# A change to a kernel

A Trainium2 kernel in raw Bass. Each change is traced through the code before it is run; then its result is given, and at the end why.

## The inputs

From the reference program:

~~~python
D_MODEL = 1024
BATCH = 1
SEQ = 1024
DEPTH = 1
DEC_BATCH = 8
DEC_SEQ = 1
PAST_LEN = 1024
PAGE_SIZE = 128
HEAD_DIM = 64
NSA_HEADS = 8
CMP_BLOCK = 32
SEL_BLOCK = 64
TOP_N = 16
WINDOW = 512
DIFF_HEADS = 4
DIFF_KV_HEADS = 2
DIFF_GROUP = DIFF_HEADS // DIFF_KV_HEADS
DIFF_VDIM = 2 * HEAD_DIM
NSA_WIDTH = NSA_HEADS * HEAD_DIM
DIFF_WIDTH = DIFF_HEADS * DIFF_VDIM
D_FF = ((8 * D_MODEL + 3 * 256 - 1) // (3 * 256)) * 256
Q_BLOCK = 128
CACHE_SIZES = (HEAD_DIM, HEAD_DIM, HEAD_DIM, HEAD_DIM, DIFF_KV_HEADS * 2 * HEAD_DIM, DIFF_KV_HEADS * DIFF_VDIM)
CACHE_W = sum(CACHE_SIZES)
WIN_W = 2 * HEAD_DIM
IN_SIZES = (NSA_WIDTH, CACHE_W, WIN_W, 3 * NSA_HEADS, DIFF_HEADS * 2 * HEAD_DIM, 2 * D_MODEL)
IN_W = sum(IN_SIZES)
FORCE_SCORE = 1e9
NEG_INF = -1e30
EPS = 1e-6
kernel_name = 'nsa_diffattn_gated_merge_step'
~~~

The reference program's inputs, by name, type and shape:

~~~text
x_prompt: float32 [1, 1024, 1024]
x_sample: float32 [8, 1, 1024]
cache_kv: float32 [1, 80, 128, 768]
state_win_kv: float32 [1, 8, 512, 128]
page_table: int32 [8, 8]
c_prompt: float32 [1, 1024]
c_sample: float32 [8, 1024]
w_ada: float32 [1, 1024, 6144]
b_ada: float32 [1, 6144]
norm1_g: float32 [1, 1024]
norm2_g: float32 [1, 1024]
w_in: float32 [1, 1024, 3992]
nsa_q_norm: float32 [1, 64]
nsa_k_norm: float32 [1, 3, 64]
nsa_cmp_wk: float32 [1, 32]
nsa_cmp_wv: float32 [1, 32]
nsa_cmp_pe: float32 [1, 32, 64]
diff_q_norm: float32 [1, 64]
diff_k_norm: float32 [1, 64]
diff_lambda: float32 [1, 4, 64]
diff_subln: float32 [1, 128]
w_br_nsa: float32 [1, 512, 1024]
w_br_diff: float32 [1, 512, 1024]
w_out: float32 [1, 1024, 1024]
w_ffn_in: float32 [1, 1024, 5632]
w_ffn_out: float32 [1, 2816, 1024]
~~~

## The kernel

This version passes the check below. Parts that the changes do not touch are left out, as marked.

~~~python
from contextlib import ExitStack
import numpy as np
import concourse.bass as bass
from concourse import mybir
F32 = mybir.dt.float32
F32R = mybir.dt.float32r
I32 = mybir.dt.int32
ALU = mybir.AluOpType
ACT = mybir.ActivationFunctionType
AX = mybir.AxisListType
ds = bass.ds
P = 128
D = 1024
KD = D // P
SEQ = 1024
TT = SEQ // P
NDEC = 8
NTOK = SEQ + NDEC
# ... lines 19 to 55 left out
    def sb(self, name, shape, dt=F32, side=None):
        return self.stack.enter_context(self.nc.sbuf_tensor(f"{self.tag}_{name}", shape, dt, side=side or self.side))
    def ps(self, name, shape, dt=F32):
        return self.stack.enter_context(self.nc.psum_tensor(f"{self.tag}_{name}", shape, dt))
    def sem(self, name):
        self.sems.append(self.nc.alloc_semaphore(f"{self.tag}_{name}"))
        return self.sems[-1]
    def pool_sem(self, name):
        return self.nc.alloc_semaphore(f"{self.tag}_{name}")
def f32(ap):
    return ap.bitcast(F32)
def modulation_and_h(nc, io, g):
    ZC = 486
    NZ = ZW // ZC
    with Scope(nc, "mod") as s:
# ... lines 71 to 87 left out
        c_in, w_in, x_in, xs_in = s.sem("c_in"), [s.sem(f"w_in{i}") for i in range(3)], [s.pool_sem(f"x_in{t}") for t in range(TT)], s.pool_sem("xs_in")
# ... lines 89 to 99 left out
        with nc.Block() as block:
            @block.sync
            def _(sp):
                sp.dma_start(c9[0:NDEC, :], io["c_sample"]).then_inc(c_in, 16)
                sp.dma_start(c9[NDEC:NC9, :], io["c_prompt"]).then_inc(c_in, 16)
                sp.dma_start(mod[:], io["b_ada"].broadcast_to([NC9, 6 * D])).then_inc(c_in, 16)
                sp.dma_start(gains[0:8, :], io["norm1_g"][0].rearrange("(k p) -> k p", p=P)).then_inc(c_in, 16)
                sp.dma_start(gains[8:16, :], io["norm2_g"][0].rearrange("(k p) -> k p", p=P)).then_inc(c_in, 16)
# ... lines 108 to 124 left out
            def _(act):
                act.wait_ge(c_in, 80)
# ... lines 127 to 195 left out
            def _(dve):
# ... lines 197 to 201 left out
                dve.wait_ge(c_in, 80)
# ... lines 203 to 205 left out
                for n in range(NMOD):
# ... lines 207 to 224 left out
                    for u in units(n):
# ... lines 226 to 231 left out
                        dve.tensor_tensor(lo, hf[u % 2][:], f32(hi), ALU.subtract).then_inc(h_split, 1)
                    if n == FIRST:
# ... lines 234 to 239 left out
                        dve.tensor_copy(g.hT_hi[:, :, SEQ:NTOK], hs[:]).then_inc(coef, 1)
                        dve.wait_ge(coef, 4)
                        dve.tensor_tensor(g.hT_lo[:, :, SEQ:NTOK], hs[:], f32(g.hT_hi[:, :, SEQ:NTOK]), ALU.subtract).then_inc(coef, 1)
# ... lines 243 to 248 left out
def project_token_major(nc, io, g, a):
    NM6 = ZW // ZCH
    ORDER = Z_ORDER
    g.tsel = a.sb("tsel", [P, SEQ])
    g.twin = a.sb("twin", [P, WINDOW + P])
    g.tcmp = a.sb("tcmp", [P, TT * 32])
# ... lines 255 to 257 left out
    with Scope(nc, "z") as s:
# ... lines 259 to 262 left out
        iot = s.sb("iot", [P, SEQ], I32)
# ... lines 264 to 271 left out
        turns = {u: i for i, u in enumerate((n, t) for n, t in units if n in closing)}
        with nc.Block() as block:
            @block.sync
            def _(sp):
                for n, c in enumerate(ORDER):
# ... lines 277 to 285 left out
            def _(pool):
# ... lines 287 to 298 left out
                table(g.tsel[:], SEQ, [[1, SEQ]], P - SEQ)
                keep(g.tsel[:], NEG, [[-1, SEQ]], SEQ - P, 1, 1)
# ... lines 301 to 303 left out
                table(g.tcmp[:], TT * 32, [[-P, TT], [32, 32]], 31)
                keep(g.tcmp[:].rearrange("p (t n) -> p t n", t=TT), NEG, [[P, TT], [-32, 32]], -31, 1, 4)
# ... lines 306 to 315 left out
            def _(act):
                for u, (n, t) in enumerate(units):
                    c = ORDER[n]
                    act.wait_ge(acc_full, u + 1)
                    act.activation(g.z[:, t, c * ZCH:(c + 1) * ZCH], acc[u % 6][:, 0:ZCH], ACT.Copy).then_inc(z_done, 1)
# ... lines 321 to 336 left out
            def _(dve):
# ... lines 338 to 342 left out
                def split(n):
# ... lines 344 to 351 left out
                    dve.tensor_tensor(wlo[j], raw, f32(whi[j]), ALU.subtract).then_inc(w_lo, 1)
                    dve.wait_ge(w_lo, n)
                    dve.sem_inc(raw_free, 1)
# ... lines 355 to 384 left out
            def _(pe):
                for u, (n, t) in enumerate(units):
# ... lines 387 to 392 left out
                    for k in range(KD):
                        for q, (x, b) in enumerate(((g.hT_hi, whi), (g.hT_lo, whi), (g.hT_hi, wlo))):
# ... lines 395 to 404 left out
def prepare_keys(nc, io, g, a):
    g.kkd = a.sb("kkd", [P, 4 * SEQ], F32R)
    g.kk = [a.sb(f"kk{i}", [P, SEQ], F32R) for i in range(2)]
    g.kk += [g.kkd[:, i * SEQ:(i + 1) * SEQ] for i in range(4)]
    g.kkc = a.sb("kkc", [P, 32], F32R)
    g.vcb = a.sb("vcb", [P, 4, HD])
    with Scope(nc, "keys") as s:
# ... lines 412 to 419 left out
        pk = [s.ps(f"pk{i}", [P, SEQ]) for i in range(2)]
# ... lines 421 to 423 left out
        with nc.Block() as block:
            @block.scalar
            def _(act):
# ... lines 427 to 430 left out
                for i in range(6):
                    act.wait_ge(kt, i + 1)
                    act.activation(g.kk[i][:], pk[i % 2][:], ACT.Copy).then_inc(khi, 1)
            @block.tensor
            def _(pe):
                pe.wait_ge(cp, 1)
                for v in range(2):
                    for t in range(TT):
                        rhs = ckp[:, t, :] if v == 0 else g.z[:, t, C_CV:C_SK]
                        mm = pe.matmul(pcmp[:, v, :], g.wcmp[:, v, 28 - 4 * t:60 - 4 * t], rhs,
                                       start=(t == 0), stop=(t == TT - 1))
                    mm.then_inc(cs, 1)
                for i in range(6):
                    pe.wait_ge(kd, i + 1)
                    if i >= 2:
                        pe.wait_ge(klo, i - 1)
                    for t in range(TT):
                        mm = pe.transpose(pk[i % 2][:, t * P:(t + 1) * P], kdup[i % 2][:, t].rearrange("p a b -> p (a b)"), g.ident[:])
                    mm.then_inc(kt, 1)
                pe.wait_ge(kd, 7)
                pe.transpose(pkc[:], kcd[:].rearrange("p a b -> p (a b)"), g.ident[0:32, 0:32]).then_inc(kt, 1)
            def low(dve, i):
                dve.wait_ge(khi, i + 1)
                dve.tensor_tensor(g.kk[i][HD:P, :], pk[i % 2][HD:P, :], f32(g.kk[i][HD:P, :]), ALU.subtract).then_inc(klo, 1)
            @block.vector
            def _(dve):
                dve.tensor_tensor(ckp[:], g.z[:, 0:TT, C_CK:C_CV], g.pe4[:].unsqueeze(1).broadcast_to([P, TT, HD]), ALU.add).then_inc(cp, 1)
                dve.memset(g.vcb[:], 0.0).then_inc(qs, 1)
                dve.wait_ge(qs, 1)
                dve.wait_ge(cs, 2)
                for h in range(4):
                    dve.tensor_copy(g.vcb[32 * h:32 * h + 32, h, :], pcmp[:, 1, :]).then_inc(qs, 1)
                dve.tensor_copy(kc[:], pcmp[:, 0, :]).then_inc(cs, 1)
                dve.wait_ge(gat, 1)
                dve.tensor_scalar(kcs[:], kcs[:], 1.0 / HD, EPS, ALU.mult, ALU.add).then_inc(cs, 1)
                for i, (c, slot, gain) in enumerate(KEYS):
                    if i >= 1:
                        dve.wait_ge(kd, i)
                    dve.tensor_tensor(knorm[:], g.z[:, 0:TT, c:c + HD],
                                      rs[:, 0:TT, slot:slot + 1].broadcast_to([P, TT, HD]), ALU.mult).then_inc(kn, 1)
                    dve.wait_ge(kn, i + 1)
                    if i >= 2:
                        dve.wait_ge(kt, i - 1)
                    gk = g.gain[:, gain + 1, :]
                    dve.tensor_tensor(kdup[i % 2][:], knorm[:].unsqueeze(2).broadcast_to([P, TT, 2, HD]),
                                      gk.unsqueeze(1).unsqueeze(1).broadcast_to([P, TT, 2, HD]), ALU.mult).then_inc(kd, 1)
                    if i >= 1:
                        low(dve, i - 1)
                low(dve, 5)
                dve.wait_ge(gat, 2)
                dve.reciprocal(kcs[:], kcs[:]).then_inc(cs, 1)
                dve.wait_ge(cs, 5)
                dve.tensor_scalar(kc[:], kc[:], kcs[:, 0:1], None, ALU.mult).then_inc(cs, 1)
                dve.wait_ge(cs, 6)
                dve.tensor_tensor(kcd[:], kc[:].unsqueeze(1).broadcast_to([32, 2, HD]),
                                  g.gain[0:32, 1:2, :].broadcast_to([32, 2, HD]), ALU.mult).then_inc(kd, 1)
                dve.wait_ge(kt, 7)
                dve.tensor_copy(g.kkc[:], pkc[:]).then_inc(cs, 1)
                dve.wait_ge(cs, 7)
                dve.tensor_tensor(g.kkc[HD:P, :], pkc[HD:P, :], f32(g.kkc[HD:P, :]), ALU.subtract).then_inc(cs, 1)
def key_chunks(n):
    return [(c, min(n, c + 512)) for c in range(0, n, 512)]
def nsa_attention(nc, io, g):
    TILES = [7, 0, 6, 1, 5, 2, 4, 3]
    NU = 2 * TT
    head_units = [(k, i, 0, 0, (i + 1) * P) if b == 0 else (k, i, 1, max(0, i - 4) * P, (i + 1) * P)
                  for k, i in enumerate(TILES) for b in range(2)]
    units = [(h, *x) for h in range(NH) for x in head_units]
    UT = len(units)
    LAG = 3
    Q_AT, T_AT, V_AT = 10, 4, 5
    items = []
    for u, x in enumerate(units):
        h, at = x[0], u % NU
        if u == 0:
            items.append(("queries", 0))
        if at == 0:
            items.append(("compressed", h))
        if at == T_AT:
            items.append(("turned", h))
        if at == V_AT:
            items.append(("blocks", h))
# ... lines 513 to 520 stand in the diff
    VCOL = (C_SV, C_WV)
    with Scope(nc, "nsa") as s:
        qd = s.sb("qd", [P, TT, 2, HD])
        qhi = [s.sb(f"qhi{i}", [P, SEQ], F32R) for i in range(2)]
        qlo = [s.sb(f"qlo{i}", [P, SEQ], F32R) for i in range(2)]
        prob = [s.sb(f"prob{i}", [P, SEQ]) for i in range(4)]
        probT = [s.sb(f"probT{i}", [P, TT, P]) for i in range(2)]
        nmax = s.sb("nmax", [P, NU])
        total = s.sb("total", [P, NU])
        share = s.sb("share", [P, 2, 2])
        scmp = s.sb("scmp", [P, TT, 32])
        cm = s.sb("cm", [P, TT])
        cs = s.sb("cs", [P, TT])
        pcT = s.sb("pcT", [P, 2, P])
        sc = [s.ps(f"sc{i}", [P, SEQ]) for i in range(2)]
# ... lines 536 to 542 stand in the diff
        c_step, c_exp, c_ev, c_add = (s.sem(n) for n in ("c_step", "c_exp", "c_ev", "c_add"))
        NC = 8
        with nc.Block() as block:
            @block.sync
            def _(sp):
                sp.wait_ge(g.rows_out, 32)
            @block.gpsimd
            def _(pool):
                for h in range(NH):
                    if h:
                        pool.wait_ge(q_ps, h)
                    for d in range(2):
                        pool.tensor_copy(qd[:, :, d, :], g.z[:, 0:TT, C_QN + h * HD:C_QN + (h + 1) * HD]).then_inc(q_dup, 1)
            @block.tensor
            def _(pe):
                def score(slot, c0, h, i, k0, k1, keys):
                    for a, b in key_chunks(k1 - k0):
                        for n, q in enumerate((qhi[h % 2], qlo[h % 2])):
                            mm = pe.matmul(sc[slot][:, c0 + a:c0 + b], q[:, i * P:(i + 1) * P], keys[:, k0 + a:k0 + b],
                                           start=(n == 0), stop=(n == 1))
                    return mm
                def transpose_probs(v):
                    nt = (units[v][5] - units[v][4]) // P
                    pe.wait_ge(p_full, v + 1)
                    for gr in range(groups[v]):
                        if gr == 0:
                            if v:
                                pe.wait_ge(tp_act, v)
                        elif second[v]:
                            pe.wait_ge(tp_dve, second[v])
                        for q in range(4 * gr, min(nt, 4 * gr + 4)):
                            mm = pe.transpose(tp[gr][:, (q - 4 * gr) * P:(q - 4 * gr + 1) * P],
                                              prob[v % 4][:, q * P:(q + 1) * P], g.ident[:])
                        mm.then_inc(tp_full, 1)
                def values(v):
                    h, k, i, b, k0, k1 = units[v]
                    nt = (k1 - k0) // P
                    if b == 0 and v >= 4:
                        pe.wait_ge(o_free, v // 2 - 1)
                    pe.wait_ge(tp_act, v + 1)
                    for gr in range(groups[v]):
                        if gr:
                            pe.wait_ge(tp_dve, second[v] + 1)
                        for q in range(4 * gr, min(nt, 4 * gr + 4)):
# ... lines 587 to 603 stand in the diff
                    if kind == "turned":
                        pe.wait_ge(c_step, x * NC + NC)
                        for half in range(2):
                            mm = pe.transpose(sc[slot][:, half * P:(half + 1) * P],
                                              scmp[:, 4 * half:4 * half + 4, :].rearrange("p t n -> p (t n)"), g.ident[:])
                        mm.then_inc(sc_full, 1)
                    if kind == "blocks":
                        pe.wait_ge(c_ev, x + 1)
                        for half in range(2):
                            mm = pe.matmul(sc[slot][:, half * 4 * HD:(half + 1) * 4 * HD], pcT[:, half, :],
                                           g.vcb[:].rearrange("p a b -> p (a b)"), start=True, stop=True)
                        mm.then_inc(sc_full, 1)
                    if kind == "unit":
                        h, k, i, b, k0, k1 = units[x]
                        score(slot, 0, h, i, k0, k1, g.kk[b]).then_inc(sc_full, 1)
                        if x >= LAG:
                            transpose_probs(x - LAG)
                        if x >= LAG + 1:
                            values(x - LAG - 1)
                for x in range(UT, UT + LAG + 1):
                    if x < UT + LAG:
                        transpose_probs(x - LAG)
                    values(x - LAG - 1)
            @block.scalar
            def _(act):
                def evacuate(v):
                    nt = (units[v][5] - units[v][4]) // P
                    n = min(4, nt)
                    act.wait_ge(tp_full, turned_up_to[v] + 1)
                    if v >= 2:
                        act.wait_ge(pv_done, v - 1)
                    act.activation(probT[v % 2][:, 0:n, :].rearrange("p a b -> p (a b)"), tp[0][:, 0:n * P],
                                   ACT.Copy).then_inc(tp_act, 1)
# ... lines 637 to 643 stand in the diff
                            evacuate(x - LAG)
                        act.wait_ge(biased, x + 1)
                        act.activation(prob[x % 4][:, 0:k1 - k0], prob[x % 4][:, 0:k1 - k0], ACT.Exp, bias=nmax[:, x % NU:x % NU + 1],
                                       scale=-1.0, accum_out=total[:, x % NU:x % NU + 1]).then_inc(p_full, 1)
                        if x % NU == 0:
                            act.wait_ge(c_step, h * NC + 2)
                            act.activation(scmp[:], scmp[:], ACT.Exp).then_inc(c_exp, 1)
                for v in range(UT - LAG, UT):
                    evacuate(v)
            @block.vector
            def _(dve):
                def finish(v):
                    h, k, i, b, k0, k1 = units[v]
                    f, at = v // 2, v % NU - 1
                    dve.wait_ge(pv_done, v + 1)
                    r = share[:, f % 2, :]
                    dve.reciprocal(r, total[:, at:at + 2]).then_inc(shares, 1)
                    dve.wait_ge(shares, 2 * f + 1)
                    dve.tensor_tensor(r, r, g.G[:, i, h * 3 + 1:h * 3 + 3], ALU.mult).then_inc(shares, 1)
                    dve.wait_ge(shares, 2 * f + 2)
                    o = g.z[:, i, C_QN + h * HD:C_QN + (h + 1) * HD]
                    dve.wait_ge(c_add, h + 1)
                    dve.scalar_tensor_tensor(out=o, in0=out[f % 2][:, 0, 0:HD], scalar=share[:, f % 2, 0:1], in1=o,
                                             op0=ALU.mult, op1=ALU.add).then_inc(o_step, 1)
                    dve.wait_ge(o_step, f + 1)
                    dve.scalar_tensor_tensor(out=o, in0=out[f % 2][:, 1, 0:HD], scalar=share[:, f % 2, 1:2], in1=o,
                                             op0=ALU.mult, op1=ALU.add).then_inc(o_free, 1)
                def compressed(h, at):
                    def step(ins, k):
                        ins.then_inc(c_step, 1)
                        dve.wait_ge(c_step, h * NC + k)
                    all32 = lambda a: a[:].unsqueeze(2).broadcast_to([P, TT, 32])
                    if at == 0:
                        step(dve.tensor_reduce(cm[:], scmp[:], AX.X, ALU.max), 1)
                        dve.tensor_tensor(scmp[:], scmp[:], all32(cm), ALU.subtract).then_inc(c_step, 1)
                    if at == 1:
                        dve.wait_ge(c_exp, h + 1)
                        step(dve.tensor_tensor(scmp[:], scmp[:], g.seen[:].rearrange("p (t n) -> p t n", t=TT), ALU.mult), 3)
                        step(dve.tensor_reduce(cs[:], scmp[:], AX.X, ALU.add), 4)
                    if at == 2:
                        step(dve.tensor_scalar(cm[:], cs[:], 1e-30, None, ALU.max), 5)
                        step(dve.reciprocal(cs[:], cm[:]), 6)
                        step(dve.tensor_tensor(cs[:], cs[:], g.G[:, 0:TT, h * 3:h * 3 + 1].rearrange("p t a -> p (t a)"), ALU.mult), 7)
                        dve.tensor_tensor(scmp[:], scmp[:], all32(cs), ALU.mult).then_inc(c_step, 1)
                def second_half(v):
                    nt = (units[v][5] - units[v][4]) // P
                    dve.wait_ge(tp_full, turned_up_to[v] + 2)
                    if v >= 2:
                        dve.wait_ge(pv_done, v - 1)
                    dve.tensor_copy(probT[v % 2][:, 4:nt, :].rearrange("p a b -> p (a b)"),
                                    tp[1][:, 0:(nt - 4) * P]).then_inc(tp_dve, 1)
                def halve_slopes(t):
                    dve.tensor_scalar(t[:], t[:], 0.5, None, ALU.mult).then_inc(tab, 1)
# ... lines 697 to 723 stand in the diff
                        table = g.tsel if b == 0 else g.twin
                        dve.wait_ge(sc_full, scored[n])
                        if x >= 4:
# ... lines 727 to 734 stand in the diff
                        v = x - LAG - 2
                        if v >= 0 and units[v][3] == 1:
                            finish(v)
                for x in range(UT, UT + LAG + 2):
                    if x < UT + LAG and groups[x - LAG] == 2:
                        second_half(x - LAG)
                    v = x - LAG - 2
                    if units[v][3] == 1:
                        finish(v)
                halve_slopes(g.tsel)
def diff_attention(nc, io, g):
    NU = 2 * TT
    groups = [(i + 4) // 4 for i in range(TT)]
    second = np.cumsum([0] + [n - 1 for n in groups]).tolist()
    NG2 = second[TT]
    NT = TT + NG2
    with Scope(nc, "dif") as s:
        qd = s.sb("qd", [P, TT, 2, 2, HD])
        qhi = [s.sb(f"qhi{m}", [P, SEQ], F32R) for m in range(2)]
        qlo = [s.sb(f"qlo{m}", [P, SEQ], F32R) for m in range(2)]
        prob = [s.sb(f"prob{i}", [P, SEQ]) for i in range(6)]
        probT = [s.sb(f"probT{i}", [P, TT, P]) for i in range(2)]
        nmax = s.sb("nmax", [P, NU])
        total = s.sb("total", [P, NU])
        share = s.sb("share", [P, TT, 2])
        factor = s.sb("factor", [P, 2])
        oss = g.oss
        junk = [s.sb(f"junk{i}", [P, P]) for i in range(2)]
        sc = [s.ps(f"sc{i}", [P, SEQ]) for i in range(2)]
        tp = [s.ps(f"tp{i}", [P, 512]) for i in range(2)]
        out = [s.ps(f"out{i}", [P, P]) for i in range(2)]
        q_dup, q_ps, q_hi, q_lo = s.sem("q_dup"), s.sem("q_ps"), s.sem("q_hi"), s.sem("q_lo")
        sc_full, sc_free = s.sem("sc_full"), s.sem("sc_free")
        tab, biased, p_full = s.sem("tab"), s.sem("biased"), s.sem("p_full")
        joined, shares = s.sem("joined"), s.sem("shares")
        tp_full, tp_act, tp_dve = s.sem("tp_full"), s.sem("tp_act"), s.sem("tp_dve")
        turn = s.sem("turn")
        pv_done, o_free, o_step = s.sem("pv_done"), s.sem("o_free"), s.sem("o_step")
        o_mean, o_root, o_inv, o_norm = s.sem("o_mean"), s.sem("o_root"), s.sem("o_inv"), s.sem("o_norm")
        def normalise_head(eng, j):
            o = g.z[:, :, C_QD + j * 2 * HD:C_QD + (j + 1) * 2 * HD]
            eng.wait_ge(o_inv, 1 if j < NDH - 1 else 2)
            eng.tensor_tensor(o, o, oss[:, :, j:j + 1].broadcast_to([P, TT, 2 * HD]), ALU.mult).then_inc(o_norm, 1)
            eng.wait_ge(o_norm, 2 * j + 1)
            eng.tensor_tensor(o, o, g.subln[:].unsqueeze(1).broadcast_to([P, TT, 2 * HD]), ALU.mult).then_inc(o_norm, 1)
        with nc.Block() as block:
            @block.gpsimd
            def _(pool):
                for j in range(NDH):
                    pool.wait_ge(q_ps, j * 2 + 1)
                    for m in range(2):
                        for d in range(2):
                            c = C_QD + (2 * j + m) * HD
                            pool.tensor_copy(qd[:, :, m, d, :], g.z[:, 0:TT, c:c + HD]).then_inc(q_dup, 1)
                pool.wait_ge(q_ps, NDH * 2 + 1)
                pool.sem_inc(q_dup, 4)
                for j in range(NDH - 1):
                    normalise_head(pool, j)
            @block.tensor
            def _(pe):
                pe.sem_inc(pv_done, 2)
                pe.sem_inc(q_ps, 1)
                def transpose_queries(j):
                    pe.wait_ge(q_dup, j * 4 + 4)
                    for m in range(2):
                        pe.wait_ge(sc_free, j * (NU + 2) + m + 1)
                        for t in range(TT):
                            mm = pe.transpose(sc[m][:, t * P:(t + 1) * P], qd[:, t, m].rearrange("p a b -> p (a b)"), g.ident[:])
                        mm.then_inc(q_ps, 1)
                def transpose_probs(j, v):
                    nt = v + 1
                    pe.wait_ge(joined, j * TT + v + 1)
                    for gr in range(groups[v]):
                        if gr == 0:
                            pe.wait_ge(tp_act, j * TT + v + 1)
                        else:
                            pe.wait_ge(tp_dve, j * NG2 + second[v] + 1)
                        for q in range(4 * gr, min(nt, 4 * gr + 4)):
                            mm = pe.transpose(tp[gr][:, (q - 4 * gr) * P:(q - 4 * gr + 1) * P],
                                              prob[2 * (v % 3)][:, q * P:(q + 1) * P], g.ident[:])
# ... lines 815 to 827 left out
                def scores(n, j, i):
                    for m in range(2):
                        pe.wait_ge(sc_free, j * (NU + 2) + 2 * i + m + 3)
                        for a, b in key_chunks((i + 1) * P):
                            for x, q in enumerate((qhi[m], qlo[m])):
                                mm = pe.matmul(sc[m][:, a:b], q[:, i * P:(i + 1) * P], g.kkd[:, ds(n * 2 * SEQ + m * SEQ + a, b - a)],
                                               start=(x == 0), stop=(x == 1))
                        mm.then_inc(sc_full, 1)
# ... lines 836 to 849 left out
            def _(act):
                act.sem_inc(tp_act, 1)
                act.sem_inc(o_free, 2)
                def finish(j, i):
                    act.wait_ge(pv_done, j * TT + i + 3)
                    act.activation(g.z[:, i, ds(j * 2 * HD + C_QD, 2 * HD)], out[i % 2][:], ACT.Copy, scale=share[:, i, 0:1]).then_inc(o_step, 1)
                    act.activation(junk[i % 2][:], out[i % 2][:], ACT.Square, scale=share[:, i, 0:1],
                                   accum_out=oss[:, i, ds(j, 1)]).then_inc(o_free, 1)
                def queries_hi(j):
                    for m in range(2):
                        act.wait_ge(q_ps, j * 2 + m + 2)
                        act.activation(qhi[m][:], sc[m][:], ACT.Copy).then_inc(q_hi, 1)
                queries_hi(0)
                for j in range(NDH):
                    for i in range(TT + 2):
                        if i > 1:
# ... lines 866 to 869 left out
                            act.activation(probT[v % 2][:, 0:n, :].rearrange("p a b -> p (a b)"), tp[0][:, 0:n * P],
                                           ACT.Copy).then_inc(tp_act, 1)
                        if i < TT:
                            for m in range(2):
                                u = 2 * i + m
                                act.wait_ge(biased, j * NU + u + 1)
# ... lines 876 to 890 left out
            def _(dve):
                dve.sem_inc(sc_free, 2)
                dve.sem_inc(tp_dve, 1)
# ... lines 894 to 897 left out
                def queries_lo(j):
                    for m in range(2):
                        dve.wait_ge(q_hi, j * 2 + m + 1)
                        dve.tensor_tensor(qlo[m][:], sc[m][:], f32(qhi[m][:]), ALU.subtract).then_inc(q_lo, 1)
                        dve.wait_ge(q_lo, j * 2 + m + 1)
                        dve.sem_inc(sc_free, 1)
# ... lines 904 to 911 left out
                for j in range(NDH):
                    dve.wait_ge(tab, j + 2)
                    for i in range(TT + 2):
# ... lines 915 to 918 left out
                        if i < TT:
                            n = (i + 1) * P
                            for m in range(2):
                                u = 2 * i + m
                                dve.wait_ge(sc_full, j * NU + u + 1)
# ... lines 924 to 928 left out
                                dve.sem_inc(turn, 1)
                                dve.tensor_tensor_reduce(prob[u % 6][:, 0:n], sc[m][:, 0:n], g.tsel[:, SEQ - n:SEQ], -1.0, 3e38,
                                                         ALU.add, ALU.min, nmax[:, u:u + 1]).then_inc(biased, 1)
                                dve.wait_ge(biased, j * NU + u + 1)
                                dve.sem_inc(sc_free, 1)
                        if 0 < i <= TT:
                            v = i - 1
                            dve.wait_ge(p_full, j * NU + 2 * v + 2)
# ... lines 937 to 970 left out
def merge_branches(nc, io, g):
    KB = NH * HD // P
    with Scope(nc, "br") as s:
# ... lines 974 to 983 left out
        NU = 4 * KB + 1
# ... lines 985 to 991 left out
        def oT(u):
            if u < NU - 1:
                half = slice(u % 2 * 512, u % 2 * 512 + 512)
                return acc[u % 6][:], g.oT_hi[:, u // 2, half], g.oT_lo[:, u // 2, half]
            return (acc[u % 6][:, 0:2 * KB * NDEC].rearrange("p (k t) -> p k t", k=2 * KB), g.oT_hi[:, :, SEQ:NTOK],
                    g.oT_lo[:, :, SEQ:NTOK])
        with nc.Block() as block:
# ... lines 999 to 1011 left out
            def _(act):
                for u in range(NU):
                    act.wait_ge(oT_ps, u + 1)
                    act.activation(oT(u)[1], oT(u)[0], ACT.Copy).then_inc(oT_hi_done, 1)
            @block.tensor
            def _(pe):
                for u in range(NU):
                    if u >= 6:
                        pe.wait_ge(oT_split, u - 5)
                    if u < NU - 1:
# ... lines 1022 to 1028 left out
                pe.wait_ge(oT_split, NU)
                with pe.Fori(0, KD // 2) as i:
                    for j in range(2):
                        n = i * 2 + j
                        pe.wait_ge(w_lo, n + 1)
                        for c in range(3):
                            tok = slice(c * TCH, (c + 1) * TCH)
                            pe.wait_ge(prod, n * 6 + c * 2 + 2)
                            for b in range(2):
                                for k in range(b * KB, (b + 1) * KB):
                                    for q, (w, o) in enumerate(((whi, g.oT_hi), (wlo, g.oT_hi), (whi, g.oT_lo))):
# ... lines 1040 to 1043 left out
                        pe.sem_inc(w_free, 1)
            @block.vector
            def _(dve):
                dve.sem_inc(raw_free, 2)
                dve.sem_inc(gate_free, 2)
                dve.sem_inc(prod, 6)
                dve.sem_inc(w_free, 2)
                def split_weights(n, j, round):
# ... lines 1052 to 1055 left out
                    dve.tensor_tensor(wlo[j][:], raw[j][:], f32(whi[j][:]), ALU.subtract).then_inc(w_lo, 1)
                    dve.wait_ge(w_lo, n + 1)
                    dve.sem_inc(raw_free, 1)
                def merge(n, j, round, more=True):
# ... lines 1060 to 1075 left out
                    dve.tensor_tensor(lo, gate[j][:, 0, :], f32(hi), ALU.subtract).then_inc(m_split, 1)
                    dve.wait_ge(m_split, n + 1)
                    dve.sem_inc(gate_free, 1)
                for u in range(NU):
                    src, hi, lo = oT(u)
                    dve.wait_ge(oT_hi_done, u + 1)
                    dve.tensor_tensor(lo, src, f32(hi), ALU.subtract).then_inc(oT_split, 1)
# ... lines 1083 to 1089 left out
def output_and_norm(nc, io, g):
    NU = TT + 1
    with Scope(nc, "out") as s:
# ... lines 1093 to 1100 left out
        ssq = s.sb("ssq", [P, NU])
        rstd = s.sb("rstd", [P, NU])
# ... lines 1103 to 1108 left out
        w_in, x_in, ga_in = g.wo_in, [s.pool_sem(f"x_in{n}") for n in range(NU)], s.sem("ga_in")
        w_hi, w_lo, acc_full, acc_free, scaled = (s.sem(x) for x in ("w_hi", "w_lo", "acc_full", "acc_free", "scaled"))
        x2_ready, ss0, sq, mean, root, xn = (s.sem(x) for x in ("x2_ready", "ss0", "sq", "mean", "root", "xn"))
        x2_out = [s.sem(f"x2_out{n}") for n in range(NU)]
# ... lines 1113 to 1122 left out
        with nc.Block() as block:
            @block.sync
            def _(sp):
# ... lines 1126 to 1130 left out
                for n, t in enumerate(tiles):
# ... lines 1132 to 1134 left out
                for n in range(NU):
                    sp.wait_ge(x2_out[n], 16)
            @block.gpsimd
            def _(pool):
                for n, t in enumerate(tiles):
# ... lines 1140 to 1142 left out
            def _(act):
                for i in range(4):
                    act.wait_ge(w_in[i], 16)
                    act.activation(whi[i // 2][:, :, i % 2 * 256:i % 2 * 256 + 256], raw[i % 2][:], ACT.Copy).then_inc(w_hi, 1)
# ... lines 1147 to 1170 left out
            def _(pe):
                pe.wait_ge(w_lo, 2)
                n = 0
                for t in order:
                    if isinstance(t, int):
                        for u in product_units(n):
# ... lines 1177 to 1183 left out
                            for k in range(KD):
                                for q, (a, b) in enumerate(((h_hi, whi), (h_lo, whi), (h_hi, wlo))):
# ... lines 1186 to 1193 left out
                    else:
                        half = int(t[-1])
                        pe.wait_ge(xn, 4 if half == 0 else NU)
# ... lines 1197 to 1204 left out
            def _(dve):
# ... lines 1206 to 1208 left out
                for i in range(4):
                    hi, lo = (w[i // 2][:, :, i % 2 * 256:i % 2 * 256 + 256] for w in (whi, wlo))
                    dve.wait_ge(w_hi, i + 1)
                    dve.tensor_tensor(lo, raw[i % 2][:], f32(hi), ALU.subtract).then_inc(w_lo, 1)
# ... lines 1213 to 1224 left out
                for t in order:
                    if isinstance(t, int):
# ... lines 1227 to 1238 left out
                        dve.sem_inc(x2_ready, 1)
# ... lines 1240 to 1244 left out
                    elif t == "decode":
# ... lines 1246 to 1250 left out
                        dve.tensor_copy(h_hi[:, :, SEQ:NTOK], hs[:]).then_inc(coef, 1)
                        dve.wait_ge(coef, 4)
                        dve.tensor_tensor(h_lo[:, :, SEQ:NTOK], hs[:], f32(h_hi[:, :, SEQ:NTOK]), ALU.subtract).then_inc(coef, 1)
                    else:
                        half = int(t[-1])
                        for k in range(KD):
# ... lines 1257 to 1262 left out
                            dve.tensor_tensor(lo, hf[u % 2][:], f32(hi), ALU.subtract).then_inc(h_split, 1)
def feed_forward(nc, io, g):
    NF = D_FF // P
    NU = TT + 1
    NO = 3 * KD
    with Scope(nc, "ffn") as s:
# ... lines 1269 to 1291 left out
        xr_in = [s.sem(f"xr_in{t}") for t in range(NU)]
# ... lines 1293 to 1299 left out
        with nc.Block() as block:
            @block.sync
            def _(sp):
# ... lines 1303 to 1310 left out
                for t in range(NU):
# ... lines 1312 to 1317 left out
            def _(act):
                def hi_hidden(f, j):
                    act.wait_ge(u_in[j], (f - j) * 16 + 32)
                    act.activation(uhi[j][:], raw_u[j][:], ACT.Copy).then_inc(u_hi_done, 1)
                def hi_output(f, j):
                    act.wait_ge(o_in[j], (f - j) * 8 + 16)
                    act.activation(ohi[j][:], raw_o[j][:], ACT.Copy).then_inc(o_hi_done, 1)
# ... lines 1325 to 1345 left out
                for c in range(3):
                    for k in range(KD):
                        tok = slice(c * TCH, min(SEQ, (c + 1) * TCH))
                        act.wait_ge(o_read, (NF - 1) * NO + c * KD + k + 5)
                        act.activation(total[:, k, tok], total[:, k, tok], ACT.Copy, scale=g.modT[:, 5 * KD + k, NDEC:NC9]).then_inc(scaled, 1)
                for t in range(4, NU):
                    act.wait_ge(y_ready, 2 * t - 6)
                    act.dma_start(xr[t % 4][0:rows(t)], x2_v[:, t, :] if t < TT else io["x2s_d"]).then_inc(xr_in[t], 16)
            def hidden(pe, f, j, before=None):
                pe.wait_ge(u_ready, f + 1)
                for c in range(3):
# ... lines 1357 to 1360 left out
                    for v, (bank, full) in enumerate(((pg, gate_full), (pv, val_full))):
                        for k in range(KD):
                            for q, (w, h) in enumerate(((uhi, h_hi), (ulo, h_hi), (uhi, h_lo))):
# ... lines 1364 to 1368 left out
            def output(pe, f, j, part):
# ... lines 1370 to 1374 left out
                for k in range(part % 2 * 4, part % 2 * 4 + 4):
                    u = c * KD + k
                    pe.wait_ge(o_read, f * NO + u + 1)
                    for q, (a, w) in enumerate(((a_hi, ohi), (a_hi, olo), (a_lo, ohi))):
# ... lines 1379 to 1395 left out
            def _(pe):
# ... lines 1397 to 1403 left out
                for t in range(NU):
                    back(pe, t)
            def split_hidden(dve, f, j):
                dve.wait_ge(u_hi_done, f + 1)
                dve.tensor_tensor(ulo[j][:], raw_u[j][:], f32(uhi[j][:]), ALU.subtract).then_inc(u_ready, 1)
                dve.wait_ge(u_ready, f + 1)
                dve.sem_inc(raw_u_free, 1)
            def split_output(dve, f, j):
                dve.wait_ge(o_hi_done, f + 1)
                dve.tensor_tensor(olo[j][:], raw_o[j][:], f32(ohi[j][:]), ALU.subtract).then_inc(o_ready, 1)
                dve.wait_ge(o_ready, f + 1)
                dve.sem_inc(raw_o_free, 1)
            def gated(dve, f, j, before=None):
                for c in range(3):
# ... lines 1418 to 1428 left out
                    dve.tensor_tensor(a_lo[j][:, tok], av[b][:], f32(a_hi[j][:, tok]), ALU.subtract).then_inc(a_ready, 1)
# ... lines 1430 to 1440 left out
            def finish(dve):
                f = NF - 1
                dve.wait_ge(o_read, f * NO + NO + 4)
                late = total[:, :, SEQ:NTOK]
                dve.tensor_tensor(late, late, g.modT[:, 5 * KD:6 * KD, 0:NDEC], ALU.mult).then_inc(scaled_s, 1)
                bank = (pg, pv)
                for t in range(NU):
# ... lines 1448 to 1456 left out
            def _(dve):
                dve.sem_inc(raw_u_free, 2)
                dve.sem_inc(raw_o_free, 2)
                dve.sem_inc(a_done, 2)
                dve.sem_inc(o_read, 4)
# ... lines 1462 to 1476 left out
def load_constants(act, io, g):
    gains = [io["nsa_q_norm"][0:1, :]] + [io["nsa_k_norm"][0, i:i + 1, :] for i in range(3)] + \
        [io["diff_k_norm"][0:1, :], io["diff_q_norm"][0:1, :]]
    for i, gn in enumerate(gains):
# ... lines 1481 to 1489 left out
def gates_and_decode(nc, io, g):
# ... lines 1491 to 1500 left out
    with Scope(nc, "dec") as s:
# ... lines 1502 to 1564 left out
        sc = s.ps("sc", [P, 512])
# ... lines 1566 to 1591 left out
        with nc.Block() as block:
# ... lines 1593 to 1724 left out
            def _(act):
# ... lines 1726 to 1747 left out
                for H in range(HALVES):
                    if H % 2 == 0 and H:
                        gates(H // 2 - 1)
                    for p in range(NP):
# ... lines 1752 to 1759 left out
                        if 1 <= h < 1 + NY:
# ... lines 1761 to 1764 left out
                            act.activation(kT[at % 3][:], kt[at % 2][:], ACT.Copy).then_inc(kt_sb, 1)
# ... lines 1766 to 1784 left out
            def _(pe):
                def gate_half(H):
# ... lines 1787 to 1793 left out
                    for k in range(4 * half, 4 * half + 4):
                        for q, (x, b) in enumerate(((whi, g.hT_hi), (wlo, g.hT_hi), (whi, g.hT_lo))):
# ... lines 1796 to 1846 left out
                def score(p, y):
# ... lines 1848 to 1850 left out
                    for q in range(4):
                        t = 4 * c + q
                        key = kT[at % 3][:, q * P:(q + 1) * P]
                        if y < 8:
                            o = S_DIF + t * R + 4 * x
                            mm = pe.matmul(sc[:, o:o + 4], key, qdb[:, p, 4 * x:4 * x + 4], start=True, stop=True)
                        elif y < 10:
                            mm = pe.matmul(sc[:, S_SEL + t * R:S_SEL + (t + 1) * R], key, qb[:, 0, p * R:(p + 1) * R], start=True, stop=True)
                        else:
                            mm = pe.matmul(sc[:, S_WIN + q * R:S_WIN + (q + 1) * R], key, qb[:, 1, p * R:(p + 1) * R], start=True, stop=True)
                    mm.then_inc(kt_used, 1)
                def new_scores(p):
                    o = S_SEL + NPAGE * R
                    pe.matmul(sc[0:1, o:o + R], knT[:, 0, p:p + 1], qb[:, 0, p * R:(p + 1) * R], start=True, stop=True)
                    o = S_WIN + NW * R
                    pe.matmul(sc[0:1, o:o + R], knT[:, 1, p:p + 1], qb[:, 1, p * R:(p + 1) * R], start=True, stop=True)
                    for x in range(4):
                        o = S_DIF + NPAGE * R + 4 * x
                        b = 2 * p + x // 2
                        pe.matmul(sc[0:1, o:o + 4], kndT[:, x % 2, b:b + 1], qdb[:, p, 4 * x:4 * x + 4], start=True, stop=True)
# ... lines 1871 to 1944 left out
            def _(dve):
# ... lines 1946 to 1950 left out
                def split(n):
# ... lines 1952 to 1957 left out
                    dve.tensor_tensor(wlo[j][:], raw[j][:], f32(whi[j][:]), ALU.subtract).then_inc(w_lo, 1)
                    dve.wait_ge(w_lo, n + 1)
                    dve.sem_inc(raw_free, 1)
                def constants():
# ... lines 1962 to 1970 left out
                    dve.tensor_tensor(g.neglam[:], lsum[:, 1:2], lsum[:, 0:1], ALU.subtract).then_inc(lam, 1)
# ... lines 1972 to 1977 left out
                def norms():
# ... lines 1979 to 1982 left out
                    dve.sem_inc(dsq_free, 1)
# ... lines 1984 to 1986 left out
                def new_queries():
# ... lines 1988 to 2003 left out
                    for b, o in enumerate((0, 5)):
# ... lines 2005 to 2007 left out
                    dve.memset(sc[:], 0.0)
# ... lines 2009 to 2034 left out
                def compressed(p):
# ... lines 2036 to 2076 left out
                def scaled_scores(p):
# ... lines 2078 to 2082 left out
                    for x in range(2):
                        src = sc[:, S_DIF:S_WIN].rearrange("p (t x k q) -> p t x k q", t=NK, x=2, k=4)[:, :, x]
                        dst = sco[:, S_DIF:S_WIN].rearrange("p (t x k q) -> p t x k q", t=NK, x=2, k=4)[:, :, x]
                        dve.tensor_tensor(dst, src, rs[:, x, 1:5, :].rearrange("p k t -> p t k").unsqueeze(3).broadcast_to([P, NK, 4, 2]), ALU.mult)
                    for at, m, j in ((S_SEL, NK, 0), (S_WIN, NW + 1, 5)):
                        ins = dve.tensor_tensor(sel3(sco[:, at:at + m * R], m), sel3(sc[:, at:at + m * R], m),
# ... lines 2089 to 2096 left out
                    for i, (at, m) in enumerate(((S_SEL, NK), (S_DIF, NK), (S_WIN, NW + 1))):
# ... lines 2098 to 2103 left out
                def shift(p):
                    dve.wait_ge(mb_ps, p + 1)
                    for i, (at, m) in enumerate(((S_SEL, NK), (S_DIF, NK), (S_WIN, NW + 1))):
                        part = sco[:, at:at + m * R].rearrange("p (t r) -> p t r", t=m)
                        ins = dve.tensor_tensor(part, part, ma[:, 368 + 32 * i:384 + 32 * i].unsqueeze(1).broadcast_to([P, m, R]), ALU.subtract)
                    ins.then_inc(shifted, 1)
                def key_sums(p):
                    dve.wait_ge(exps, p + 1)
                    for i, (at, m) in enumerate(((S_SEL, NK), (S_DIF, NK), (S_WIN, NW + 1))):
                        ins = dve.tensor_reduce(ps[:, i, :], sco[:, at:at + m * R].rearrange("p (t r) -> p r t", t=m), AX.X, ALU.add)
                    ins.then_inc(sums, 1)
                def outputs(p):
# ... lines 2116 to 2122 left out
                    for i in range(4):
                        if i < 2:
                            for b, wt in enumerate((weight[:, i:i + 1], weight[:, 2 + i:3 + i], tab[:, T_S + i:T_S + i + 1])):
# ... lines 2126 to 2138 left out
                def decode(p, h):
                    if h == 1:
                        if p:
                            outputs(p - 1)
                        compressed(p)
# ... lines 2144 to 2175 left out
                for H in range(HALVES):
# ... lines 2177 to 2184 left out
                    if H == HALVES - 6:
# ... lines 2186 to 2188 left out
                        dve.tensor_tensor(zlo, zraw, f32(zhi), ALU.subtract).then_inc(z_lo, 1)
# ... lines 2190 to 2192 left out
                for b, gt in enumerate((1, 2, 0)):
# ... lines 2194 to 2279 left out
_OUTS = [("y_p", (1, SEQ, D)), ("y_s", (NDEC, 1, D)), ("kv_p", (1, 1, SEQ, CACHE_W)),
         ("kv_s", (1, NDEC, 1, CACHE_W)), ("win_p", (1, 1, WINDOW, 128)), ("win_s", (1, NDEC, WINDOW, 128))]
_SCRATCH = [("mod_d", (NC9, 6 * D)), ("gate_d", (MC, NTOK)), ("x2_d", (SEQ, D)), ("x2s_d", (NDEC, D)), ("new_d", (NDEC, C_G - C_CK)), ("dec_d", (NDEC * 8, 5 * HD))]
def kernel(**inputs):
# ... lines 2284 to 2288 left out
    for name, a in inputs.items():
        a = _np.ascontiguousarray(a)
        arrays[f"in_{name}"] = a
        io[name] = nc.dram_tensor(f"in_{name}", a.shape, mybir.dt.from_np(a.dtype), kind="ExternalInput").ap()
    arrays["in_dec_tab"] = decode_table()
    io["dec_tab"] = nc.dram_tensor("in_dec_tab", (16, T_END), F32, kind="ExternalInput").ap()
    for name, shape in _OUTS:
        io[name] = nc.dram_tensor(f"out_{name}", shape, F32, kind="ExternalOutput").ap()
    for name, shape in _SCRATCH:
# ... lines 2298 to 2301 left out
~~~

## The check

Each version is built for the chip and then run in the instruction-level simulator with its race detector on. The run must end, and the outputs must be finite and agree with the reference within bounds. A version can fail by a data race, a semaphore race, a deadlock, NaN or inf, wrong values, a read of memory that it has not written, or a refusal by the build. The simulator fills memory that was never written with NaN and refuses most reads of bytes that still belong to an earlier tile.

## Change 1, to the kernel above

~~~diff
--- before.py
+++ after.py
@@ -513,8 +513,8 @@
         if at == Q_AT and h + 1 < NH:
             items.append(("queries", h + 1))
         items.append(("unit", u))
-    place = {x: n for n, x in enumerate(items)}
     scored = np.cumsum([kind != "queries" for kind, x in items]).tolist()
+    HALF = SEQ // 2
     groups = [(x[5] - x[4] + 511) // 512 for x in units]
     turned_up_to = np.cumsum([0] + groups).tolist()
     second = np.cumsum([0] + [n - 1 for n in groups]).tolist()
@@ -536,7 +536,7 @@
         tp = [s.ps(f"tp{i}", [P, 512]) for i in range(2)]
         out = [s.ps(f"out{i}", [P, 2, P]) for i in range(2)]
         q_dup, q_ps, q_hi = s.sem("q_dup"), s.sem("q_ps"), s.sem("q_hi")
-        sc_full, sc_free = s.sem("sc_full"), s.sem("sc_free")
+        sc_full, q_lo, c_in = s.sem("sc_full"), s.sem("q_lo"), s.sem("c_in")
         tab, biased, p_full = s.sem("tab"), s.sem("biased"), s.sem("p_full")
         tp_full, tp_act, tp_dve = s.sem("tp_full"), s.sem("tp_act"), s.sem("tp_dve")
         pv_done, o_free, shares, o_step = s.sem("pv_done"), s.sem("o_free"), s.sem("shares"), s.sem("o_step")
@@ -587,17 +587,28 @@
                             mm = pe.matmul(out[v // 2 % 2][:, b, :], probT[v % 2][:, q, :],
                                            g.z[:, k0 // P + q, VCOL[b]:VCOL[b] + P], start=(q == 0), stop=(q == nt - 1))
                     mm.then_inc(pv_done, 1)
+                def drained(kind, x):
+                    if kind == "queries":
+                        pe.wait_ge(q_lo, 2 * x + 2)
+                    if kind == "compressed":
+                        pe.wait_ge(c_in, x + 1)
+                    if kind == "turned":
+                        pe.wait_ge(c_ev, x + 1)
+                    if kind == "blocks":
+                        pe.wait_ge(c_add, x + 1)
+                    if kind == "unit":
+                        pe.wait_ge(biased, x + 1)
                 for n, (kind, x) in enumerate(items):
                     slot = n % 2
                     if n >= 2:
-                        pe.wait_ge(sc_free, n - 1)
+                        drained(*items[n - 2])
                     if kind == "queries":
                         pe.wait_ge(q_dup, 2 * x + 2)
                         for t in range(TT):
                             mm = pe.transpose(sc[slot][:, t * P:(t + 1) * P], qd[:, t].rearrange("p a b -> p (a b)"), g.ident[:])
                         mm.then_inc(q_ps, 1)
                     if kind == "compressed":
-                        pe.wait_ge(sc_free, place["queries", x] + 1)
+                        pe.wait_ge(q_lo, 2 * x + 2)
                         for i in range(TT):
                             mm = score(slot, 32 * i, x, i, 0, 32, g.kkc)
                         mm.then_inc(sc_full, 1)
@@ -637,7 +648,8 @@
                 for n, (kind, x) in enumerate(items):
                     if kind == "queries":
                         act.wait_ge(q_ps, x + 1)
-                        act.activation(qhi[x % 2][:], sc[n % 2][:], ACT.Copy).then_inc(q_hi, 1)
+                        for a in range(0, SEQ, HALF):
+                            act.activation(qhi[x % 2][:, a:a + HALF], sc[n % 2][:, a:a + HALF], ACT.Copy).then_inc(q_hi, 1)
                     if kind == "unit":
                         h, k, i, b, k0, k1 = units[x]
                         if x >= LAG:
@@ -697,27 +709,27 @@
                 for n, (kind, x) in enumerate(items):
                     at_sc = sc[n % 2]
                     if kind == "queries":
-                        dve.wait_ge(q_hi, x + 1)
-                        dve.tensor_tensor(qlo[x % 2][:], at_sc[:], f32(qhi[x % 2][:]), ALU.subtract).then_inc(sc_free, 1)
+                        for y, a in enumerate(range(0, SEQ, HALF)):
+                            dve.wait_ge(q_hi, 2 * x + y + 1)
+                            dve.tensor_tensor(qlo[x % 2][:, a:a + HALF], at_sc[:, a:a + HALF], f32(qhi[x % 2][:, a:a + HALF]),
+                                              ALU.subtract).then_inc(q_lo, 1)
                     if kind == "compressed":
+                        if x:
+                            dve.wait_ge(biased, x * NU)
                         for t in (g.tcmp, g.tsel, g.twin):
                             halve_slopes(t)
                         dve.wait_ge(tab, x * 3 + 3)
                         dve.wait_ge(sc_full, scored[n])
                         tn = lambda a: a.rearrange("p (t n) -> p t n", t=TT)
-                        dve.tensor_tensor(scmp[:], tn(at_sc[:, 0:TT * 32]), tn(g.tcmp[:]), ALU.add).then_inc(sc_free, 1)
-                        dve.wait_ge(sc_free, n + 1)
+                        dve.tensor_tensor(scmp[:], tn(at_sc[:, 0:TT * 32]), tn(g.tcmp[:]), ALU.add).then_inc(c_in, 1)
+                        dve.wait_ge(c_in, x + 1)
                     if kind == "turned":
                         dve.wait_ge(sc_full, scored[n])
                         dve.tensor_copy(pcT[:].rearrange("p a b -> p (a b)"), at_sc[:, 0:2 * P]).then_inc(c_ev, 1)
-                        dve.wait_ge(c_ev, x + 1)
-                        dve.sem_inc(sc_free, 1)
                     if kind == "blocks":
                         dve.wait_ge(sc_full, scored[n])
                         dve.tensor_copy(g.z[:, 0:TT, C_QN + x * HD:C_QN + (x + 1) * HD],
                                         at_sc[:, 0:TT * HD].rearrange("p (t d) -> p t d", d=HD)).then_inc(c_add, 1)
-                        dve.wait_ge(c_add, x + 1)
-                        dve.sem_inc(sc_free, 1)
                     if kind == "unit":
                         h, k, i, b, k0, k1 = units[x]
                         w = SEQ if b == 0 else WINDOW + P
@@ -727,8 +739,6 @@
                             dve.wait_ge(tp_full, turned_up_to[x - 3])
                         dve.tensor_tensor_reduce(prob[x % 4][:, 0:k1 - k0], at_sc[:, 0:k1 - k0], table[:, w - (k1 - k0):w], -1.0, 3e38,
                                                  ALU.add, ALU.min, nmax[:, x % NU:x % NU + 1]).then_inc(biased, 1)
-                        dve.wait_ge(biased, x + 1)
-                        dve.sem_inc(sc_free, 1)
                         compressed(h, x % NU)
                         if x >= LAG and groups[x - LAG] == 2:
                             second_half(x - LAG)
~~~

### Trace

1. Diff inventory.
   - Hunk 1: drops `place`, adds `HALF = SEQ // 2` = 512.
   - Hunk 2: drops semaphore `sc_free`, adds `q_lo` and `c_in`.
   - Hunk 3 (PE): adds `drained(kind, x)`. `sc[slot]` reuse now waits on `q_lo`, `c_in`, `c_ev`, `c_add` or `biased`, and "compressed" waits on `q_lo`.
   - Hunk 4 (ACT): the `qhi` copy is split into two 512-column halves, so `q_hi` gains 2 per head.
   - Hunk 5 (DVE): `qlo` is split likewise. A wait `biased, x * NU` comes before the slope halving, and `c_in` replaces `sc_free`. The own waits and `sem_inc` after "turned" and "blocks" go.
   - Hunk 6 (DVE): the wait on `biased` and the `sem_inc` after each unit go.

2. Names. `place` was read only in the replaced "compressed" line. `sc_free` in this function appears only in lines the diff removes; `diff_attention` makes its own. `c_in` in `modulation_and_h` carries the tag "mod", so the new allocation under the "nsa" scope does not reuse that name. The function now holds 20 semaphores, fewer than the 22 in the `diff_attention` list. The inner variables `a` and `y` are used by no closure that takes them from outside. Closed.

3. Item order, head 0: n=0 queries 0, n=1 compressed 0, n=2..5 units 0..3, n=6 turned 0, n=7 unit 4, n=8 blocks 0, n=9 unit 5, up to unit 9, then queries 1, unit 10, on to unit 15, then compressed 1. PE at n=1 waits `q_lo` >= 2. At n=2, `drained("queries", 0)` asks `q_lo` >= 2. At n=3 it asks `c_in` >= 1, at n=4 `biased` >= 1. At n=8 (blocks, slot 0) it drains turned 0 through `c_ev` >= 1; at n=10 (unit 6) it drains blocks 0 through `c_add` >= 1. The end of the loop takes the unit two items earlier, `biased` >= 127 at most. Each target equals the count its increment gives: two `q_lo` per head, one `c_in`, one `c_ev`, one `c_add`, one `biased` per unit.

4. Does each signal cover every reader of the slot? "queries" has two readers, ACT and DVE. The DVE half y waits `q_hi` >= 2x+y+1, and `q_lo` reaches 2x+2 only after DVE half 1, which waited for ACT half 1; the ScalarE queue is strict FIFO, so ACT half 0 is complete too. The other kinds have one DVE reader, and that reader carries the increment. PE therefore writes neither bank while a read is in flight. Closed by `.then_inc(q_lo, 1)` and its siblings being attached to the reading instruction.

5. Does splitting make ACT and DVE meet in one PSUM bank? The Trainium skill states that reads against reads on the same bank and quadrant also collide. `sc[i]` is 1024 fp32, 4 KiB, two 2 KiB banks, and the two `sc` tensors come first in this scope's PSUM allocations. Halves are columns 0..511 and 512..1023, one bank each. DVE half 0 starts at `q_hi` = 2x+1, when ACT may be in half 1, the other bank. DVE half 1 waits for `q_hi` = 2x+2, when ACT has left. The key chunks at 512 columns need the same bank alignment for matmul outputs. Closed.

6. Can a `q_hi` wait be met by the wrong increment? Head 0 brings it to 1 then 2, head 1 to 3 then 4, all from ACT in order. No printed line of the function waits for the old count `x + 1` on `q_hi`. For head 7 the last wait is 16 = 8 * 2. Closed.

7. Reuse of `qhi` and `qlo`. Queries 2 overwrite index 0. ACT waits `q_ps` >= 3; those PE transposes come after every score of head 0, and matmuls complete in program order. DVE's reads of `qhi[0]` for head 0 finished before PE passed `q_lo` >= 2 at compressed 0. DVE writes `qlo[0]` after `q_hi` >= 5, which follows the same chain. PE reads both operands of head x only after `q_lo` >= 2x+2, which implies both `q_hi` halves. Slices are plain 512-wide fp32/float32r views; the existing code uses `f32(...)` on slices as well. Closed.

8. The removed DVE wait on `biased` ordered later DVE work behind the reduce. What follows now?
   - `compressed(h, at)` touches `scmp`, `cm`, `cs` only; not `prob`, `nmax` or the tables.
   - `second_half` touches `tp[1]` and `probT`, behind `tp_full` and `pv_done`.
   - `finish` touches `share`, `total`, `out` and `z`, each behind its own waits.
   - The next unit uses `prob[(x+1) % 4]` and another `nmax` column.
   
   Reuse of `prob[x % 4]` at x=4 waits `turned_up_to[1]`, unit 0's transposes, which followed `p_full` and so `biased` >= 1. The same chain frees the `nmax` column 16 units later.

9. Tables. Compressed x rewrites `g.tsel` and `g.twin`, read by unit 16x-1 just before. That is a write after read on VectorE with no wait left from hunk 6. The new `dve.wait_ge(biased, x * NU)` asks 16 for x=1, the count after unit 15, and 112 for x=7. `g.tcmp` was last read by the add counted in `c_in`, and `dve.wait_ge(c_in, x + 1)` follows it at once. `tab` >= 3x+3 orders the new values before their readers.

10. The last `halve_slopes(g.tsel)` after the tail loop has no direct `biased` wait. Does it race with unit 126, the last reader of `tsel`? The last `finish(127)` waits `pv_done` >= 128; that needs values of 127, which need `tp_act` >= 128, `tp_full` >= 192, `p_full` >= 128 and thereby ACT's `biased` >= 128. Closed by `dve.wait_ge(pv_done, v + 1)`.

11. `scmp`. The add is followed by the `c_in` wait, so the `tensor_reduce` at unit 0 reads settled data. For x >= 1 the write comes after `sc_full` >= `scored[n]`, past the PE transposes of turned x-1, which waited `c_step` for the last multiply. The `c_exp` wait at unit 1 covers the subtraction through ACT's `c_step` >= 8h+2. Later steps keep their waits.

12. Removed waits after "turned" and "blocks". `pcT` is read only by PE behind `c_ev` >= x+1, and is rewritten by turned x+1 after `sc_full` passed blocks x. The `g.z` columns written by blocks are next touched by `finish`, which has `dve.wait_ge(c_add, h + 1)`. First such call for head 0 is at x=6 (v=1), after blocks 0 at n=8. The removed `sem_inc` instructions were what needed the waits, since a sequencer increment does not prove completion; both went together.

13. `share` reuse at pair f+2: PE opened that pair's outputs only after `o_free` >= f+1, so the second multiply-add of pair f is complete before `pv_done` lets the reciprocal run. It does not rest on the removed waits.

14. Deadlock. PE's new waits name item n-2 only, and DVE processes items in the same order; the `biased` wait asks for DVE's own already issued reduces, whose inputs came from PE earlier. No cycle appears.

15. Weighing. No fault was found. The riskiest access is the slope halving right after an unwaited table read; `dve.wait_ge(biased, x * NU)` closes it, and the tail copy is closed through `pv_done`. The second risk, ACT against DVE in `sc`, is closed by halves of exactly one bank. The forecast is that the check is passed.

Verdict before the run: it passes the check (chance of passing: 92 in 100).

### Result

The version passed the check. It also gave the right result on a Trainium2 chip.

## Why change 1 passed

A near version failed with a data race:

~~~text
RaceCondition: Single-core race (core 0)
WRITE(at_twin) without proper synchronization with prior op READ(at_twin) which is DVE instruction #615, but this WRITE is only synchronized with DVE instructions through #613.
[cut]
~~~

From that version to this one:

~~~diff
--- before.py
+++ after.py
@@ -715,4 +715,6 @@
                                               ALU.subtract).then_inc(q_lo, 1)
                     if kind == "compressed":
+                        if x:
+                            dve.wait_ge(biased, x * NU)
                         for t in (g.tcmp, g.tsel, g.twin):
                             halve_slopes(t)
~~~

The most fragile place is the slope halving in `compressed`. `halve_slopes` rewrites `g.twin` in place on VectorE, and unit 16x-1 (b = 1) read that table just before. The change removed `dve.wait_ge(biased, x + 1)` after each reduce, so no other wait before the rewrite covers the last table read. `dve.wait_ge(biased, x * NU)` restores it: at x = 1 it asks for 16, the count after unit 15; at x = 7 it asks for 112.

The near version lacks exactly these two lines. Its message names a write of `at_twin` against a read by DVE #615, with synchronisation only through #613. The read is likely unit 15's `tensor_tensor_reduce`; the message does not name the writer's number. In the earlier passing kernel the removed per-unit wait protected the table.

The rule, that a VectorE write needs synchronization with a prior read even on the same engine, comes from the message. The Trainium skill's VectorE page shows only that same-engine read-after-write is unsafe without a semaphore and does not measure this write-after-read. The near version on a chip: not run.

The other risk, ScalarE and VectorE both reading `sc`, holds because each 512-column half is one 2 KiB bank and `dve.wait_ge(q_hi, 2 * x + y + 1)` keeps VectorE off the half in use.

The trace in hindsight. The forecast was right. Step 9 decided it: it found the unordered table rewrite and the line that orders it.

Step 3, "`biased` >= 127 at most", is false: the last item is unit 127, two items earlier is unit 125, so `drained` asks 126 at most.

Step 9, "`g.tsel` and `g.twin`, read by unit 16x-1", is false for `g.tsel`: unit 16x-1 has b = 1 and reads only `g.twin`; `g.tsel` was last read by unit 16x-2. The count x * NU covers both.

Step 14, "PE's new waits name item n-2 only", is false: "compressed" also waits `q_lo` >= 2x+2, which names queries x, seven items earlier for x >= 1. DVE handles that item earlier in the same order, so no cycle follows.

Step 8, "touches `scmp`, `cm`, `cs` only", is false to the letter: `compressed` also reads `g.seen` and `g.G`. Nothing in the function writes either, so the conclusion stands.

The pass settles for the simulator that the halved copies in `sc` and the removed waits after "turned" and "blocks" leave no race, and the chip gave the right result. No step rested on left-out lines, except for constants such as `NH`.

To carry over. When per-item waits on an engine's own semaphore are removed, find each later in-place rewrite of a table which those items read, and check that a wait that covers the last reader, directly or through other engines, or an explicit drain stands before it.
